# A change to a kernel

A Trainium2 kernel in raw Bass. Each change is traced through the code before it is run; then its result is given, and at the end why.

## The inputs

From the reference program:

~~~python
D_MODEL = 1024
BATCH = 1
SEQ = 256
DEPTH = 1
DEC_BATCH = 8
DEC_SEQ = 8
PAST_LEN = 2048
PAGE_SIZE = 128
N_META = 16
HEAD_DIM = 64
A_WIDTH = D_MODEL // 2
A_HEADS = A_WIDTH // HEAD_DIM
B_WIDTH = D_MODEL // 2
B_HEADS = B_WIDTH // HEAD_DIM
W_LORA = 64
A_LORA = 64
G_LORA = 128
A_PROJ = 3 * A_WIDTH + W_LORA + A_LORA + G_LORA
B_PROJ = 3 * B_WIDTH + B_HEADS
P_TOTAL = A_PROJ + B_PROJ + 2 * D_MODEL
N_GROUPS = 4
EXP_PER_GROUP = 8
N_EXPERTS = N_GROUPS * EXP_PER_GROUP
TOP_K_IN_GROUP = 2
EXPERT_FF = D_MODEL // 4
Q_BLOCK = 128
RMS_EPS = 1e-6
GN_EPS = 64e-5
NEG_INF = -1e30
kernel_name = 'rwkv7_fox_gated_hier_moe_step'
~~~

The reference program's inputs, by name, type and shape:

~~~text
x_prompt: float32 [1, 256, 1024]
x_sample: float32 [8, 8, 1024]
cache_k: float32 [1, 160, 128, 8, 64]
cache_v: float32 [1, 160, 128, 8, 64]
cache_logf: float32 [1, 160, 128, 8]
state_rwkv: float32 [1, 8, 8, 64, 64]
state_shift: float32 [1, 8, 1792]
page_table: int32 [8, 16]
meta_tokens: float32 [16, 1024]
ln1_w: float32 [1, 1024]
w_in: float32 [1, 1024, 5384]
rwkv_mu: float32 [1, 1792]
rwkv_w0: float32 [1, 512]
rwkv_w2: float32 [1, 64, 512]
rwkv_a0: float32 [1, 512]
rwkv_a2: float32 [1, 64, 512]
rwkv_g2: float32 [1, 128, 512]
rwkv_k_k: float32 [1, 512]
rwkv_k_a: float32 [1, 512]
rwkv_r_k: float32 [1, 8, 64]
rwkv_lnx_w: float32 [1, 512]
rwkv_lnx_b: float32 [1, 512]
fox_q_norm: float32 [1, 64]
fox_k_norm: float32 [1, 64]
fox_f_bias: float32 [1, 8]
proj_a: float32 [1, 512, 1024]
proj_b: float32 [1, 512, 1024]
w_out: float32 [1, 1024, 1024]
ln2_w: float32 [1, 1024]
router_grp: float32 [1, 1024, 4]
router_exp: float32 [1, 1024, 32]
exp_w1: float32 [1, 32, 1024, 256]
exp_w3: float32 [1, 32, 1024, 256]
exp_w2: float32 [1, 32, 256, 1024]
ln_f: float32 [1024]
~~~

## The kernel

This version passes the check below. Parts that the changes do not touch are left out, as marked.

~~~python
import math
import concourse.bass as bass
from concourse import mybir
from contextlib import ExitStack
DM, SEQ, NMETA, HD = 1024, 256, 16, 64
DB, DS = 8, 8
PAGE, NPAGES = 128, 16
AW = BW = DM // 2
NH = AW // HD
NPAIR = NH // 2
LORA, GL = 64, 128
AP_ = 3 * AW + 2 * LORA + GL
# ... lines 13 to 15 left out
NS = DB * DS
T = LP + NS
P = 128
# ... lines 19 to 28 left out
SLOTS, SLOT = 8, 2048
# ... lines 30 to 62 left out
def build(nc, A, O):
# ... lines 64 to 68 left out
    def S(name):
        if name not in sems:
            sems[name] = nc.alloc_semaphore(name=name)
        return sems[name]
# ... lines 73 to 76 left out
    with ctx:
        NF = 53000
        arena = ctx.enter_context(nc.sbuf_tensor("arena", [P, NF], f32))
        pt_row = ctx.enter_context(nc.sbuf_tensor("pt_row", [1, DB * NPAGES], i32))
        pt_col = ctx.enter_context(nc.sbuf_tensor("pt_col", [P, 1], i32))
        bank = [ctx.enter_context(nc.psum_tensor(f"bank{i}", [P, 512], f32)) for i in range(8)]
        slot = [arena[:, i * SLOT:(i + 1) * SLOT] for i in range(SLOTS)]
        full = [S(f"slot_full{i}") for i in range(SLOTS + 7)]
        keep = Space(arena, SLOTS * SLOT, NF)
# ... lines 86 to 105 left out
        tail = NF - 4 * SLOT
        wslot = slot + [arena[:, base + i * SLOT:base + (i + 1) * SLOT] for i in range(3)]
        wslot += [arena[:, tail + i * SLOT:tail + (i + 1) * SLOT] for i in range(4)]
        assert 3 * SLOT <= ATILES * ZC + NPAIR * T
        ln_row = A["ln_rows"]
# ... lines 111 to 137 left out
        def page_numbers(sp, s, b):
            return [sp.value_load(pt_row[0:1, bass.ds(b * NPAGES + 4 * (s % 4) + n, 1)], min_val=0,
                                  max_val=A["ck"].shape[0] - 1) for n in range(4)]
        def load_pages(sp, s, pages):
            src = A["ck"] if s < 4 else A["cv"]
            for n in range(4):
                sp.dma_start(slot[s][:, n * BW:(n + 1) * BW],
                             src[bass.ds(pages[n], 1)].rearrange("a p n -> (a p) n")).then_inc(full[s], 16)
        def merge_load(n):
            if n >= 12:
                return A["w_out"][n - 12]
            dd, part = divmod(n, 3)
            return A["w_proj"][dd] if part == 2 else A["w_gate"][2 * dd + part]
        def expert_load(sp, q, part, j):
            s = QE * part + j
            sp.dma_start(wslot[s], A["w_exp"][QE * q + j, part]).then_inc(full[s], 16)
        zslots = [(0, 1), (2, 3), (4, 5)]
        aslots = [6, 7, 0, 1, 2, 3, 4]
        with nc.Block("proj") as block:
            @block.sync
            def _(sp):
                sp.dma_start(xt[0:NMETA, 0, :], A["meta"]).then_inc(S("x_in0"), 16)
                sp.dma_start(xt[NMETA:P, 0, :], A["xp"][0:P - NMETA, :]).then_inc(S("x_in0"), 16)
                sp.dma_start(xt[:, 1, :], A["xp"][P - NMETA:2 * P - NMETA, :]).then_inc(S("x_in1"), 16)
                sp.dma_start(xt[0:NMETA, 2, :], A["xp"][2 * P - NMETA:SEQ, :]).then_inc(S("x_in2"), 16)
                sp.dma_start(xt[NMETA:ROWS[2], 2, :], A["xs"]).then_inc(S("x_in2"), 16)
                sp.dma_start(lnb, ln_row[0, :].partition_broadcast(P)).then_inc(S("ln_in"), 16)
                for c, pair in enumerate(zslots):
                    for half, s in enumerate(pair):
                        sp.dma_start(slot[s], A["w_zb"][c, half]).then_inc(full[s], 16)
                for c, s in enumerate(aslots):
                    if s < 6:
                        sp.wait_ge(S("zb_ps"), 3 * (s // 2) + 3)
                    sp.dma_start(slot[s], A["w_za"][c]).then_inc(full[s], 16)
# ... lines 172 to 177 left out
            def _(pool):
# ... lines 179 to 231 left out
                nc.gpsimd.dma_start(A["cn_dram"], cn_tm[NMETA:ROWS[2], :]).then_inc(S("cn_out"), 16)
                pool.wait_ge(S("cn_out"), 16)
                nc.gpsimd.dma_start(cn8, A["cn_dram"].rearrange("(b t) h -> t b h", t=DS)).then_inc(S("cn_in"), 16)
# ... lines 235 to 249 left out
            def _(act):
                ch = Chain(act, S("act_self"))
                act.dma_start(prm_rows[0:NPRM, :], A["prm"]).then_inc(S("prm_in"), 16)
                act.dma_start(wf, A["w_f"]).then_inc(S("wf_in"), 16)
                act.dma_start(shift_tm, A["shift"]).then_inc(S("shift_in"), 16)
                act.dma_start(qkn, A["qkn"].partition_broadcast(P)).then_inc(S("fp_in"), 16)
                act.dma_start(fb, A["fb"].partition_broadcast(P)).then_inc(S("fp_in"), 16)
                act.dma_start(pt_row[:, :], A["pt"]).then_inc(S("pt_in"), 16)
                act.dma_start(pt_col[:, :], A["pt"].rearrange("a n -> n a")).then_inc(S("pt_in"), 16)
# ... lines 259 to 265 left out
                for i, n in enumerate(ROWS):
                    act.wait_ge(S("xT_ps"), 2 * i + 2)
                    nc.scalar.activation(xnT[:, 4:8, i * P:i * P + n],
                                         bank[2 * i + 1][:, :].rearrange("p (k t) -> p k t", k=4)[:, :, 0:n],
                                         ACT.Copy).then_inc(S("xnT_b"), 1)
                for c in range(3):
                    for i, n in enumerate(ROWS):
                        q = 3 * c + i
                        act.wait_ge(S("zb_ps"), q + 1)
                        nc.scalar.activation(zb[0:n, i, c * BW:(c + 1) * BW], bank[q % 6][0:n, :],
                                             ACT.Copy).then_inc(S("zb_sb"), 1)
# ... lines 277 to 288 left out
                for j in range(1, ATILES, 2):
                    act.wait_ge(S("za_ps"), j + 1)
                    b = bank[j % 4]
                    nc.scalar.activation(za[:, j, 1:1 + LP], b[:, 0:LP], ACT.Copy)
                    nc.scalar.activation(za[:, j, 1 + LP:ZC].rearrange("p (b c) -> p b c", b=DB)[:, :, 1:],
                                         b[:, LP:T].rearrange("p (b c) -> p b c", b=DB), ACT.Copy)\
                        .then_inc(S("za_sb_odd"), 1)
                for i, n in enumerate(ROWS):
                    act.wait_ge(S("qkT_ps"), 2 * i + 2)
                    nc.scalar.activation(qkT[:, 4:8, i * P:i * P + n],
                                         bank[4 + (2 * i + 1) % 3][:, :].rearrange("p (k t) -> p k t", k=4)[:, :, 0:n],
                                         ACT.Copy).then_inc(S("qkT_b"), 1)
            @block.tensor
            def _(pe):
# ... lines 303 to 322 left out
                for c, pair in enumerate(zslots):
                    for s in pair:
                        ring.fills[s] += 1
                        pe.wait_ge(full[s], 16 * ring.fills[s])
                    for i, n in enumerate(ROWS):
# ... lines 328 to 330 left out
                        for k in range(KT):
                            w = slot[pair[k // 4]].rearrange("p (k n) -> p k n", k=4)
# ... lines 333 to 343 left out
                for c, s in enumerate(aslots):
                    ring.fills[s] += 1
                    pe.wait_ge(full[s], 16 * ring.fills[s])
                    w = slot[s].rearrange("p (k n) -> p k n", k=KT)
# ... lines 348 to 477 left out
        with nc.Block("fox") as block:
# ... lines 479 to 532 left out
            def _(act):
                with act.Fori(0, NPAIR) as g:
# ... lines 535 to 539 left out
                    for m, (e, i) in enumerate(cases):
                        nq, nk = NQ[i], NK[i]
                        act.wait_ge(S("fpt_ps"), g * C + m + 1)
                        if i < 2:
                            nc.scalar.activation(fpt[:, m, 0:i + 1, :], bank[6 + m % 2][:, 0:(i + 1) * P]
                                                 .rearrange("p (t q) -> p t q", q=P), ACT.Copy)\
                                .then_inc(S("fpt_sb"), 1)
                        else:
                            nc.scalar.activation(fpt[:, m, 0:2, 0:nq], bank[6 + m % 2][:, 0:2 * P]
                                                 .rearrange("p (t q) -> p t q", q=P)[:, :, 0:nq], ACT.Copy)
                            nc.scalar.activation(fpt[0:NMETA, m, 2, 0:nq], bank[6 + m % 2][0:NMETA, 2 * P:2 * P + nq],
                                                 ACT.Copy).then_inc(S("fpt_sb"), 1)
# ... lines 552 to 597 left out
        with nc.Block("rwkv_pre") as block:
            @block.sync
            def _(sp):
                sp.dma_start(lora, A["lora"]).then_inc(S("lora_in"), 16)
# ... lines 602 to 635 left out
            def _(act):
# ... lines 637 to 649 left out
                for g in range(NPAIR):
                    act.wait_ge(S("g_ps"), g + 1)
                    nc.scalar.activation(gate[:, g, :], bank[g][:, 0:T], ACT.Copy).then_inc(S("gate_sb"), 1)
# ... lines 653 to 746 left out
        with nc.Block("rwkv_pairs") as block:
            @block.sync
            def _(sp):
                sview = A["state"].rearrange("b (g h) v k -> g b v h k", h=2)
# ... lines 751 to 933 left out
            def _(act):
                with act.Fori(0, NPAIR) as g:
                    act.wait_ge(S("alT_ps"), g + 1)
                    nc.scalar.activation(rr[:, :, 0].rearrange("p j h k -> p j (h k)"), b3(0), ACT.Copy, scale=-1.0)\
                        .then_inc(S("al_sb"), 1)
                    act.wait_ge(S("vT_ps"), g + 1)
                    nc.scalar.activation(vtm, b3(1), ACT.Copy).then_inc(S("vtm_sb"), 1)
                    act.wait_ge(S("beT_ps"), g + 1)
                    nc.scalar.activation(betm, b3(0), ACT.Copy).then_inc(S("betm_sb"), 1)
                    act.wait_ge(S("keT_ps"), g + 1)
                    nc.scalar.activation(ketm, b3(1), ACT.Copy).then_inc(S("betm_sb"), 1)
                    act.wait_ge(S("bv_ps"), g + 1)
                    nc.scalar.activation(rr[:, :, 1], bank[2][:, 0:NT * P].rearrange("p (j h v) -> p j h v", j=NT, h=2),
                                         ACT.Copy, scale=-1.0).then_inc(S("bv_sb"), 1)
                    act.wait_ge(S("rw_free"), g + 1)
                    for n, (mt, m) in enumerate(((x2t, x2), (x1t, x1), (x2t, None))):
                        for h in range(2):
# ... lines 951 to 953 left out
                            nc.scalar.activation(mt[:, h], b3(6 + h), ACT.Copy).then_inc(S("sqt_sb"), 1)
                        if m is not None:
                            for h in range(2):
                                act.wait_ge(S("sq_ps"), g * 4 + 2 * n + h + 1)
                                nc.scalar.activation(m[:, h], b3(h), ACT.Copy).then_inc(S("sq_sb"), 1)
                    act.wait_ge(S("st_ps"), g + 2)
                    for h in range(2):
                        r = slice(h * HD, (h + 1) * HD)
                        nc.scalar.activation(s0bd[r, :, r], bank[0][r, :].rearrange("p (b v) -> p b v", b=DB), ACT.Copy)\
                            .then_inc(S("s0_sb"), 1)
                    act.wait_ge(S("wt_ps"), g + 1)
                    nc.scalar.activation(wt, b3(1), ACT.Copy).then_inc(S("wt_sb"), 1)
                    act.wait_ge(S("ox_ps"), g + 1)
                    nc.scalar.activation(otmp, bank[4][:, 0:T], ACT.Copy).then_inc(S("ox_sb"), 1)
                    for i, (lo, hi) in enumerate(((0, 4), (4, 8), (8, 9))):
                        act.wait_ge(S("so_ps"), g * 3 + i + 1)
                        nc.scalar.activation(sout[:, lo:hi, :], bank[5 + i][0:HD, 0:(hi - lo) * P]
                                             .rearrange("p (i t) -> p i t", t=P), ACT.Copy).then_inc(S("so_sb"), 1)
# ... lines 972 to 1014 left out
                    for c in range(NCH):
                        j, r, s = c // 8, slice(32 * (c % 8 // 2), 32 * (c % 8 // 2) + 32), c % 2
                        dve.wait_ge(S("u_ps"), g * NCH + c + 1)
                        nc.vector.scalar_tensor_tensor(out=um2[r, j, s, :], in0=bank[c % 2][r, 0:P],
                                                       scalar=cm2[r, s:s + 1], in1=xm2[r, j, s, :],
                                                       op0=mult, op1=add).then_inc(S("um_ready"), 1)
                        dve.wait_ge(S("s_ps"), g * NCH + c + 1)
                        for h in range(2):
                            d = slice(h * HD, (h + 1) * HD)
                            st = nc.vector.scalar_tensor_tensor(out=sbd[d, (c + 1) % 2, d], in0=sbd[d, c % 2, d],
                                                                scalar=ppend[d, c:c + 1], in1=bank[2 + c % 2][d, d],
                                                                op0=mult, op1=add)
                        st.then_inc(S("s_ready"), 1)
                    dve.wait_ge(S("us_ready"), g * 2 + 2)
                    ch(nc.vector.tensor_reduce(ut, us.rearrange("p b v -> p v b"), AX.X, add))
                    dve.wait_ge(S("uu_raw"), g + 1)
                    nc.vector.tensor_tensor(uu[:, 2, :], uu[:, 2, :], ut, add).then_inc(S("uu_ready"), 1)
                    dve.wait_ge(S("s_ready"), g * NCH + NCH)
                    for h in range(2):
                        d = slice(h * HD, (h + 1) * HD)
                        ch(nc.vector.tensor_copy(snew[d, 0, :], sbd[d, NCH % 2, d]))
                        ch(nc.vector.tensor_tensor(snew[d, 1:, :], s0bd[d, :, d], bc(ppend[d, NCH:], 2, HD), mult))
                        for q in range(2):
                            dve.wait_ge(S("sn_ps"), g * 2 + q + 1)
                            v = snew[d, 1 + 4 * q:5 + 4 * q, :]
                            ch(nc.vector.tensor_tensor(v, v, bank[6 + q][d, :].rearrange("p (b v) -> p b v", b=4)[:, :, d],
                                                       add))
                    dve.sem_inc(S("snew_ready"), 1)
                    dve.wait_ge(S("ocd_ps"), g + 1)
                    dve.wait_ge(S("ox_sb"), g + 1)
                    for j, n in enumerate(ROWS):
                        c = slice(j * P, j * P + n)
                        o = nc.vector.tensor_tensor(ar[:, AL, bass.ds(g, 1), c].rearrange("p a t -> p (a t)"),
                                                    bank[j][:, 0:n], otmp[:, c], add)
                        if j < NT - 1:
                            ch(o)
                    ch(o)
                    dve.sem_inc(S("o_ready"), 1)
                    assert ch.n == per, ch.n
        retire()
        low = Space(arena, base, base + ATILES * ZC)
        oo = low(NPAIR, T)
        osq = low(NPAIR, T)
        oT = lambda g: ar[:, AL, g, 0:T]
        with nc.Block("rwkv_post") as block:
            @block.tensor
            def _(pe):
                for g in range(NPAIR):
                    nc.tensor.matmul(bank[g][:, 0:T], headones, oT(g), start=True, stop=True)\
                        .then_inc(S("om_ps"), 1)
                for g in range(NPAIR):
                    pe.wait_ge(S("osq_ready"), g + 1)
                    nc.tensor.matmul(bank[4 + g][:, 0:T], headones, osq[:, g, :], start=True, stop=True)\
                        .then_inc(S("ov_ps"), 1)
            @block.scalar
            def _(act):
                for g in range(NPAIR):
                    act.wait_ge(S("oc_ready"), g + 1)
                    nc.scalar.activation(osq[:, g, :], oo[:, g, :], ACT.Square).then_inc(S("osq_ready"), 1)
                act.wait_ge(S("ov_ready"), 1)
                nc.scalar.activation(osq, osq, ACT.Sqrt).then_inc(S("ort_ready"), 1)
            @block.vector
            def _(dve):
                ch = Chain(dve, S("post_dve"))
                for g in range(NPAIR):
                    dve.wait_ge(S("om_ps"), g + 1)
                    nc.vector.scalar_tensor_tensor(out=oo[:, g, :], in0=bank[g][:, 0:T], scalar=-1.0 / HD, in1=oT(g),
                                                   op0=mult, op1=add).then_inc(S("oc_ready"), 1)
                dve.wait_ge(S("oc_ready"), 4)
                for g in range(NPAIR):
                    dve.wait_ge(S("ov_ps"), g + 1)
                    ch(nc.vector.tensor_scalar(osq[:, g, :], bank[4 + g][:, 0:T], 1.0 / HD, GN_EPS, mult, add))
                dve.sem_inc(S("ov_ready"), 1)
                dve.wait_ge(S("ort_ready"), 1)
                ch(nc.vector.reciprocal(f4(osq), f4(osq)))
                ch(nc.vector.tensor_tensor(oo, oo, osq, mult))
                for g in range(NPAIR):
                    ch(nc.vector.tensor_scalar(oo[:, g, :], oo[:, g, :], prm[:, LNW + g:LNW + g + 1],
                                               prm[:, LNB + g:LNB + g + 1], mult, add))
                ch(nc.vector.tensor_tensor(oo, oo, bonus, add))
# ... lines 1095 to 1128 stand in the diff
            return s[:, n * BW:(n + 1) * BW]
        with nc.Block("cache") as block:
            @block.sync
            def _(sp):
                sp.dma_start(vnew[:, 0, :], A_vs[0]).then_inc(S("vnew_in0"), 16)
                for b in range(1, DB):
# ... lines 1135 to 1152 stand in the diff
                ch = Chain(pool, S("cache_pool"))
                nc.gpsimd.indirect_dma_start(lfg, None, A["clf"], bass.IndirectOffsetOnAxis(ap=pt_col[:, 0:1], axis=0))\
                    .then_inc(S("lfg_in"), 16)
                ch(nc.gpsimd.memset(tri_key, 1.0))
                ch(nc.gpsimd.affine_select(out=tri_key, in_=tri_key, compare_op=ALU.is_gt, fill=0.0, base=0,
                                           pattern=[[-1, P]], channel_multiplier=1))
                ch(nc.gpsimd.memset(rsuf[:, DB * NPAGES * NH:], 0.0))
                pool.sem_inc(S("tri_ready"), 1)
                ch(nc.gpsimd.memset(qs, 0.0))
                pool.sem_inc(S("qs_zero"), 1)
                ch(nc.gpsimd.memset(hsel, 0.0))
                ch(nc.gpsimd.tensor_tensor(hs8, ident[:, 0:NH], ident[:, 32:32 + NH], add))
                for i in (2, 3):
                    ch(nc.gpsimd.tensor_tensor(hs8, hs8, ident[:, 32 * i:32 * i + NH], add))
# ... lines 1167 to 1178 stand in the diff
                lv = lfg.rearrange("p (k h) -> p k h", h=NH)
                for h in range(NH):
                    mm = nc.tensor.transpose(bank[h // 4][:, (h % 4) * P:(h % 4 + 1) * P], lv[:, :, h], ident)
                    if h % 4 == 3:
                        mm.then_inc(S("lfT_ps"), 1)
                for s in range(4):
                    for i in range(4):
                        mm = nc.tensor.matmul(bank[4 + s][32 * i:32 * i + 32, :], ident[:, 32 * s:32 * s + 32],
                                              q_all.rearrange("p b g c -> p (b g c)"), start=True, stop=True)
                    mm.then_inc(S("qs_ps"), 1)
                pe.wait_ge(S("tri_ready"), 1)
                pe.wait_ge(S("later_ready"), 1)
                for q in range(2):
                    nc.tensor.matmul(bank[2 + q][:, :], tri_key, lfT[:, 4 * q:4 * q + 4, :].rearrange("p h n -> p (h n)"),
                                     start=True, stop=False)
                    nc.tensor.matmul(bank[2 + q][:, :], ones, later[:, 4 * q:4 * q + 4, :].rearrange("p h n -> p (h n)"),
                                     start=False, stop=True).then_inc(S("rsuf_ps"), 1)
                def scores(b):
                    if b == 0:
                        pe.wait_ge(S("rsuf_sb"), 2)
                        pe.wait_ge(S("qs_sb"), 4)
                        pe.wait_ge(S("hsel_ready"), 1)
                    pe.wait_ge(S("kT_done"), 4 * b + 4)
                    for t in range(4):
                        e, d2 = divmod(t, 2)
                        for g in range(NPAIR):
# ... lines 1205 to 1211 stand in the diff
                        for i in range(4):
                            r = slice(32 * i, 32 * i + NH)
                            mm = nc.tensor.matmul(bank[i][32 * g:32 * g + 32, :], hsel[r, g, :], rsT[r, b % 2, :],
                                                  start=False, stop=True)
                    mm.then_inc(S("sco_ps"), 1)
                    if b:
                        pe.wait_ge(S("pn_sb"), b)
                    else:
                        pe.wait_ge(S("o_zero"), 1)
                    for g in range(NPAIR):
                        nc.tensor.matmul(bank[4][32 * g:32 * g + 2 * DS, 0:DS], q_all[:, b, g, :],
                                         knT[:, g, b * DS:(b + 1) * DS], start=True, stop=False)
                    for g in range(NPAIR):
                        mm = nc.tensor.matmul(bank[4][32 * g:32 * g + 2 * DS, 0:DS],
                                              newmask[:, b, 2 * g:2 * g + 2, :].rearrange("p h q -> p (h q)"),
                                              ident[0:DS, 0:DS], start=False, stop=True)
                    mm.then_inc(S("scn_ps"), 1)
                def turn_probs(b):
                    pe.wait_ge(S("exp_done"), 5 * b + 5)
                    for n in range(NPAGES):
                        mm = nc.tensor.matmul(bank[5 + n // 8][:, (n % 8) * NH * DS:(n % 8 + 1) * NH * DS],
                                              pp[:, n, :], valid,
                                              start=True, stop=True)
                        if n % 8 == 7:
                            mm.then_inc(S("pT_ps"), 1)
                    nc.tensor.matmul(bank[4][0:DS, 64:64 + NH * DS], pn, valid, start=True, stop=True)\
# ... lines 1238 to 1251 stand in the diff
                    pe.wait_ge(S("pn_sb"), b + 1)
                    pe.wait_ge(S(f"vnew_in{b % 2}"), 16 * (b // 2 + 1))
                    for g in range(NPAIR):
                        mm = nc.tensor.matmul(bank[7][32 * g:32 * g + 2 * DS, 0:P], pTn[:, 2 * DS * g:2 * DS * (g + 1)],
                                              vnew[:, b % 2, g * P:(g + 1) * P], start=False, stop=True)
# ... lines 1257 to 1264 stand in the diff
                for b in range(DB):
                    turn_probs(b)
                    if b < DB - 1:
                        scores(b + 1)
                    weigh(b)
                    turn_out(b)
            @block.scalar
            def _(act):
                for q in range(2):
                    act.wait_ge(S("lfT_ps"), q + 1)
                    nc.scalar.activation(lfT[:, 4 * q:4 * q + 4, :], bank[q][:, :].rearrange("p (h n) -> p h n", h=4),
                                         ACT.Copy).then_inc(S("lfT_sb"), 1)
                act.wait_ge(S("qs_zero"), 1)
                for s in range(4):
                    act.wait_ge(S("qs_ps"), s + 1)
                    nc.scalar.activation(qs.rearrange("p b (g s) c -> p b g s c", s=4)[:, :, :, s, 0:2 * DS],
                                         bank[4 + s][:, :].rearrange("p (b g c) -> p b g c", b=DB, g=NPAIR),
                                         ACT.Copy).then_inc(S("qs_sb"), 1)
                rv = rsuf[:, 0:DB * NPAGES * NH].rearrange("p (n h) -> p h n", h=NH)
                for q in range(2):
                    act.wait_ge(S("rsuf_ps"), q + 1)
                    nc.scalar.activation(rv[:, 4 * q:4 * q + 4, :], bank[2 + q][:, :].rearrange("p (h n) -> p h n", h=4),
                                         ACT.Copy).then_inc(S("rsuf_sb"), 1)
                for b in range(DB):
# ... lines 1289 to 1311 stand in the diff
                    nc.vector.transpose(rsT[:, b % 2, :].rearrange("p (n k) -> p n k", k=32), src)\
                        .then_inc(S("rsT_done"), 1)
                for m in (0, 1):
                    turn_keys(0, m)
                lt = later.rearrange("p h (b n) -> p (h b) n", n=NPAGES)
                lf_ = lfT.rearrange("p h (b n) -> p (h b) n", n=NPAGES)
                ch(nc.vector.memset(lt[:, :, NPAGES - 1], 0.0))
                dve.wait_ge(S("lfT_sb"), 2)
                for n in range(NPAGES - 2, -1, -1):
                    ch(nc.vector.tensor_tensor(lt[:, :, n], lt[:, :, n + 1], lf_[:, :, n + 1], add))
                dve.sem_inc(S("later_ready"), 1)
                for m in (2, 3):
                    turn_keys(0, m)
                dve.wait_ge(S("qs_sb"), 4)
                ch(nc.vector.memset(bank[4][:, 0:DS], 0.0))
                ch(nc.vector.memset(bank[7][:, 0:P], 0.0))
                dve.sem_inc(S("o_zero"), 1)
                dve.wait_ge(S("rsuf_sb"), 2)
                dve.wait_ge(S("tri_ready"), 1)
                turn_bias(0)
                def scale_out(b):
                    dve.wait_ge(S("att_ps"), b + 1)
                    nc.vector.tensor_scalar(osb, bank[7][:, 0:P], rs[:, b % 2:b % 2 + 1], None, mult)\
                        .then_inc(S("o_sb"), 1)
                def keep_out(b):
                    dve.wait_ge(S("oT_ps"), b + 1)
                    for e in range(2):
                        r = slice(e * HD, (e + 1) * HD)
                        o = nc.vector.tensor_copy(obT[r, :, LP + b * DS:LP + (b + 1) * DS],
                                                  bank[7][r, P:P + NH * DS].rearrange("p (g e q) -> p g e q",
                                                                                      g=NPAIR, e=2)[:, :, e, :])
                        if e == 0:
                            ch(o)
# ... lines 1345 to 1350 stand in the diff
                        ch(nc.vector.tensor_reduce(mx[:, i:i + 1], bank[i][:, :] if i < 4 else bank[4][:, 0:DS],
# ... lines 1352 to 1375 stand in the diff
                keep_out(DB - 1)
        retire()
        sp6 = Space(arena, base + ATILES * ZC + NPAIR * T, NF)
        h2 = sp6(NT, DM)
        mark6 = sp6.at
        mT = sp6(KT, T)
        xt6 = sp6(NT, DM)
        sga, sgb, tga, tgb = (sp6(2, T) for _ in range(4))
        mfills = cache_fills
        ND = DM // P
        WO = 12
        with nc.Block("merge") as block:
            @block.sync
            def _(sp):
                sp.dma_start(xt6[0:NMETA, 0, :], A["meta"]).then_inc(S("xr_in"), 16)
                sp.dma_start(xt6[NMETA:P, 0, :], A["xp"][0:P - NMETA, :]).then_inc(S("xr_in"), 16)
                sp.dma_start(xt6[:, 1, :], A["xp"][P - NMETA:2 * P - NMETA, :]).then_inc(S("xr_in"), 16)
                sp.dma_start(xt6[0:NMETA, 2, :], A["xp"][2 * P - NMETA:SEQ, :]).then_inc(S("xr_in"), 16)
                sp.dma_start(xt6[NMETA:ROWS[2], 2, :], A["xs"]).then_inc(S("xr_in"), 16)
                for n in range(SLOTS, WO + 4):
                    dd, part = divmod(n - SLOTS, 3)
                    sp.wait_ge(S("mg_ps"), 8 * dd + (2, 6, 8)[part])
                    sp.dma_start(slot[n % SLOTS], merge_load(n)).then_inc(full[n % SLOTS], 16)
                for j in range(QE):
                    dd, part = divmod(SLOTS + j, 3)
                    sp.wait_ge(S("mg_ps"), 8 * dd + (2, 6, 8)[part])
                    expert_load(sp, 0, 0, j)
            @block.tensor
            def _(pe):
                def have(n):
                    pe.wait_ge(full[n % SLOTS], mfills[n % SLOTS] + 16 * (n // SLOTS + 1))
                for d in range(ND):
                    b0 = 4 * (d % 2)
                    n = 3 * (d // 2) + d % 2
                    have(n)
                    if d >= 2:
                        pe.wait_ge(S("sgm_sb"), 2 * (d - 2) + 2)
                        pe.wait_ge(S("tg_sb"), 2 * (d - 2) + 2)
                    w = slot[n % SLOTS].rearrange("p (k a n) -> p k a n", k=KT, a=2)
                    for a in range(2):
                        for k in range(KT):
                            mm = nc.tensor.matmul(bank[b0 + a][:, 0:T], w[:, k, a, :], xnT[:, k, :],
                                                  start=(k == 0), stop=(k == KT - 1))
                        mm.then_inc(S("mg_ps"), 1)
                    n = 3 * (d // 2) + 2
                    have(n)
                    w = slot[n % SLOTS].rearrange("p (d a k n) -> p d a k n", d=2, a=2, k=4)
                    for a, src in enumerate((gate, obT)):
                        for k in range(4):
                            mm = nc.tensor.matmul(bank[b0 + 2 + a][:, 0:T], w[:, d % 2, a, k, :], src[:, k, :],
                                                  start=(k == 0), stop=(k == 3))
                        mm.then_inc(S("mg_ps"), 1)
                pe.wait_ge(S("m_ready"), ND)
                for k in range(KT):
                    n = WO + k // 2
                    if k % 2 == 0:
                        have(n)
                    w = slot[n % SLOTS].rearrange("p (k n) -> p k n", k=2)
                    for i, r in enumerate(ROWS):
                        for half in range(2):
                            mm = nc.tensor.matmul(bank[2 * i + half][0:r, :], mT[:, k, i * P:i * P + r],
                                                  w[:, k % 2, half * 512:(half + 1) * 512],
                                                  start=(k == 0), stop=(k == KT - 1))
                            if k == KT - 1:
                                mm.then_inc(S("ho_ps"), 1)
            @block.scalar
            def _(act):
                for d in range(ND):
                    b0 = 4 * (d % 2)
                    if d >= 2:
                        act.wait_ge(S("tg_sb"), 2 * (d - 2) + 2)
                    for a, sgx in enumerate((sga, sgb)):
                        act.wait_ge(S("mg_ps"), 4 * d + a + 1)
                        nc.scalar.activation(sgx[:, d % 2, :], bank[b0 + a][:, 0:T], ACT.Sigmoid)\
                            .then_inc(S("sgm_sb"), 1)
            @block.gpsimd
            def _(pool):
                for d in range(ND):
                    pool.wait_ge(S("tg_sb"), 2 * d + 2)
                    nc.gpsimd.tensor_tensor(mT[:, d, :], tga[:, d % 2, :], tgb[:, d % 2, :], add)\
# ... lines 1456 to 1497 left out
        with nc.Block("route") as block:
            @block.sync
            def _(sp):
                sp.dma_start(lnb2, ln_row[1, :].partition_broadcast(P)).then_inc(S("ln2_in"), 16)
                sp.dma_start(wr, A["w_r"]).then_inc(S("wr_in"), 16)
# ... lines 1503 to 1519 left out
            def _(act):
# ... lines 1521 to 1526 left out
                for i, n in enumerate(ROWS):
                    act.wait_ge(S("x2T_ps"), 2 * i + 2)
                    nc.scalar.activation(x2T[:, 4:8, i * P:i * P + n],
                                         bank[2 * i + 1][:, :].rearrange("p (k t) -> p k t", k=4)[:, :, 0:n],
                                         ACT.Copy).then_inc(S("x2T_b"), 1)
# ... lines 1532 to 1666 left out
        ofull = full[12:15]
# ... lines 1668 to 1672 left out
        with nc.Block("moe") as block:
            @block.sync
            def _(sp):
                for q in range(1, NQD):
# ... lines 1677 to 1680 left out
                    if q == OVQ - 1:
                        n_pass = sp.value_load(np_i[0:1, 0:1], min_val=1, max_val=MAXOV)
                        with sp.Fori(0, n_pass) as p:
                            e = sp.value_load(gop_i[0:1, bass.ds(p, 1)], min_val=0, max_val=NE - 1)
                            sp.wait_ge(S("o_free"), p + 1)
                            for part in range(3):
                                sp.dma_start(ow[part], A["w_exp"][bass.ds(e, 1), part]
                                             .rearrange("a p n -> (a p) n")).then_inc(ofull[part], 16)
            @block.tensor
            def _(pe):
# ... lines 1691 to 1704 left out
                def hidden(q):
# ... lines 1706 to 1708 left out
                    for k in range(KT):
                        part = k // 4
                        for j in range(QE):
                            s = QE * part + j
                            if k % 4 == 0:
                                pe.wait_ge(full[s], efills[s] + 16 * (q + 1))
# ... lines 1715 to 1730 left out
                def outputs(q):
# ... lines 1732 to 1740 left out
                    for half in range(2):
                        for f in range(2):
                            for j in range(QE):
                                s = 2 * QE + j
                                if half == 0 and f == 0:
                                    pe.wait_ge(full[s], efills[s] + 16 * (q + 1))
# ... lines 1747 to 1794 left out
                for q in range(NQD):
# ... lines 1796 to 1801 left out
                    if q == OVQ - 1:
                        scatter(q)
                        pe.wait_ge(S("hacc"), 6 * q + 6)
                        n_pass = pe.value_load(np_i[0:1, 0:1], min_val=1, max_val=MAXOV)
# ... lines 1806 to 1810 left out
            def _(act):
                def halves(src, dst, wait, done, v):
                    for half in range(2):
                        act.wait_ge(S(wait), v + half + 1)
                        nc.scalar.activation(dst(half), bank[src + half][:, :], ACT.Copy).then_inc(S(done), 1)
# ... lines 1816 to 1821 left out
                def overflow(p):
                    halves(0, xgh(0), "o_xg_ps", "o_xg_sb", p * 2)
                    act.wait_ge(S("o_gT_ps"), p + 1)
                    nc.scalar.activation(gT, bank[6][:, 0:NT * P].rearrange("p (i t) -> p i t", i=NT), ACT.Copy)\
# ... lines 1826 to 1829 left out
                    nc.scalar.activation(hT.rearrange("p f t -> p (f t)"), bank[3][:, 0:FF], ACT.Copy)\
# ... lines 1831 to 1833 left out
                for q in range(NQD):
# ... lines 1835 to 1843 left out
                    nc.scalar.activation(hT.rearrange("p f t -> p (f t)"), bank[3][:, 0:FF], ACT.Copy)\
# ... lines 1845 to 1849 left out
                    nc.scalar.activation(gT, bank[6][:, 0:NT * P].rearrange("p (i t) -> p i t", i=NT), ACT.Copy)\
                        .then_inc(S("gT_sb"), 1)
                    if q == OVQ - 1:
                        act.wait_ge(S("ys_ps"), 6 * q + 6)
                        n_pass = act.value_load(np_i[0:1, 0:1], min_val=1, max_val=MAXOV)
# ... lines 1855 to 1858 left out
            def _(dve):
# ... lines 1860 to 1906 left out
                for q in range(NQD):
# ... lines 1908 to 1915 left out
                    if q == OVQ - 1:
                        accumulate(q)
                        dve.wait_ge(S("hacc"), 6 * q + 6)
                        n_pass = dve.value_load(np_i[0:1, 0:1], min_val=1, max_val=MAXOV)
# ... lines 1920 to 1957 left out
def kernel(**inputs):
# ... lines 1959 to 1973 left out
    w13 = _np.concatenate([w1, w3], 3).transpose(0, 2, 1, 3).reshape(NE, P, 2, SLOT).transpose(0, 2, 1, 3)
    w2 = x["exp_w2"][0].reshape(NE, 2, P, DM).transpose(0, 2, 1, 3).reshape(NE, 1, P, SLOT)
    rows = [x["rwkv_mu"], x["rwkv_w0"], x["rwkv_a0"], x["rwkv_k_k"], x["rwkv_k_a"], x["rwkv_r_k"],
            x["rwkv_lnx_w"], x["rwkv_lnx_b"]]
    arrays = {
        "xp": x["x_prompt"][0], "xs": x["x_sample"].reshape(NS, DM), "meta": x["meta_tokens"],
        "w_zb": w_zb.reshape(3, 2, P, SLOT), "w_za": w_za.reshape(ATILES // 2, P, SLOT),
        "w_f": w_in[:, AP_ + 3 * BW:g0].reshape(KT, P, NH).transpose(1, 0, 2),
        "w_gate": w_gate.reshape(DM // P, P, SLOT), "w_proj": w_proj.reshape(DM // (2 * P), P, SLOT),
        "w_out": x["w_out"][0].reshape(4, 2, P, DM).transpose(0, 2, 1, 3).reshape(4, P, SLOT),
# ... lines 1984 to 1990 left out
        "pt": x["page_table"].reshape(1, DB * NPAGES),
        "ck": x["cache_k"][0].reshape(-1, PAGE, BW), "cv": x["cache_v"][0].reshape(-1, PAGE, BW),
        "clf": x["cache_logf"][0].reshape(-1, PAGE * NH),
# ... lines 1994 to 2000 left out
    A, O, maps = {}, {}, {}
    for n, a in arrays.items():
        a = _np.ascontiguousarray(a)
        maps["in_" + n] = a
        A[n] = nc.dram_tensor("in_" + n, a.shape, _mybir.dt.from_np(a.dtype), kind="ExternalInput").ap()
    for n, s in outs.items():
        O[n] = nc.dram_tensor("out_" + n, s, _mybir.dt.float32, kind="ExternalOutput").ap()
    A["cn_dram"] = nc.dram_tensor("cn_dram", (NS, NH), _mybir.dt.float32, kind="Internal").ap()
    build(nc, A, O)
# ... lines 2010 to 2017 left out
~~~

## The check

Each version is built for the chip and then run in the instruction-level simulator with its race detector on. The run must end, and the outputs must be finite and agree with the reference within bounds. A version can fail by a data race, a semaphore race, a deadlock, NaN or inf, wrong values, a read of memory that it has not written, or a refusal by the build. The simulator fills memory that was never written with NaN and refuses most reads of bytes that still belong to an earlier tile. The race detector takes semaphore waits and drains, with what follows from them, as order. Queue order serves between TensorE's matmuls and transposes, except in the row-tile case below; on another engine it does not order a compute instruction's write after an earlier compute instruction's read, whatever the distance. It also counts as data races, when nothing orders them, two engines on one PSUM bank and 32-partition quadrant, reads included; two matmuls from different row tiles of one tiling mode into one bank and quadrant; and two Pool instructions in which different Q7 cores both read or both write the same 16 partitions, the cores being counted from each operand's start partition. A wait on an engine's compute instruction covers its earlier compute instructions. Most reads of SBUF or PSUM bytes last written under another tensor's name are refused, padding included.

## Change 1, to the kernel above

~~~diff
--- before.py
+++ after.py
@@ -1095,34 +1095,30 @@
                 ch(nc.vector.tensor_tensor(gate, gate, oo, mult))
         retire()
         sp5 = Space(arena, base + ATILES * ZC + NPAIR * T, NF)
-        lfg = sp5(PAGE * NH)
         rsuf = sp5(DB * NPAGES * NH + 32 - NH)
-        tri_key = sp5(P)
-        kT = sp5(2 * NH, NPAGES * 32)
+        kT = [sp5(2 * NH, NPAGES * 32) for _ in range(2)]
         rsT = sp5(2, NPAGES * 32)
         hsel = sp5(NPAIR, 32)
         hs8 = sp5(NH)
         qs = Space(arena, base, base + ATILES * ZC)(DB, 2 * NH, 32)
         mark_pp = sp5.at
         pp = sp5(NPAGES, PAGE)
+        pT = sp5(NPAGES, NH * DS)
         pre = Space(arena, mark_pp, sp5.at)
         lfT, later = (pre(NH, DB * NPAGES) for _ in range(2))
+        lfg = pre(PAGE * NH)
+        osb = sp5(P)
+        tri_key = osb
         pn = sp5(DS)
-        pT = sp5(NPAGES, NH * DS)
         pTn = sp5(NH * DS, parts=DS)
-        osb = sp5(P)
         vnew = sp5(2, BW, parts=DS)
         mx, nm, sums, rs = (sp5(n) for n in (5, 1, 5, 2))
-        NVX = 3
-        vslot = slot[4:8] + [sp5(SLOT) for _ in range(NVX)]
-        NV = len(vslot)
-        vpool = [S(f"v_full{i}") for i in range(NV)]
+        vpool = [S(f"v_full{m}") for m in range(4)]
         valid = ident.rearrange("p (g c) -> p g c", g=NPAIR)[:, :, 0:2 * DS]
         first_fill = [16 * (1 + (s in aslots)) if s < 6 else 16 for s in range(SLOTS)]
-        kneed = lambda b, s: first_fill[s] + 64 * (b + 1)
-        def vfull(k):
-            return (full[4 + k], first_fill[4 + k] + 64) if k < 4 else (vpool[k % NV], 64 * (k // NV + (k % NV >= 4)))
-        cache_fills = [kneed(DB - 1, s) for s in range(4)] + [vfull(s)[1] for s in range(4)]
+        kneed = lambda b, m: first_fill[m] + 64 * (b + 1)
+        vneed = lambda b, m: (vpool[m], 64 * b) if b else (full[4 + m], first_fill[4 + m] + 64)
+        cache_fills = [kneed(DB - 1, m) for m in range(4)] + [first_fill[4 + m] + 64 for m in range(4)]
         def page_load(eng, dst, src, page, sem):
             eng.dma_start(dst, src[bass.ds(page, 1)].rearrange("a p n -> (a p) n")).then_inc(sem, 16)
         def page_part(s, n):
@@ -1135,18 +1131,17 @@
                     if b >= 2:
                         sp.wait_ge(S("att_ps"), b - 1)
                     sp.dma_start(vnew[:, b % 2, :], A_vs[b]).then_inc(S(f"vnew_in{b % 2}"), 16)
-                    pages = []
                     for m in range(4):
-                        pages += [sp.value_load(pt_row[0:1, b * NPAGES + 4 * m + n:b * NPAGES + 4 * m + n + 1])
-                                  for n in range(4)]
+                        pages = [sp.value_load(pt_row[0:1, b * NPAGES + 4 * m + n:b * NPAGES + 4 * m + n + 1])
+                                 for n in range(4)]
                         sp.wait_ge(S("kT_done"), 4 * (b - 1) + m + 1)
                         for n in range(4):
-                            page_load(sp, page_part(slot[m], n), A["ck"], pages[4 * m + n], full[m])
+                            page_load(sp, page_part(slot[m], n), A["ck"], pages[n], full[m])
                 for n in range(4):
                     sp.wait_ge(S("kT_done"), 4 * (DB - 1) + n + 1)
                     sp.dma_start(slot[n], merge_load(n)).then_inc(full[n], 16)
                 for n in range(4, SLOTS):
-                    sp.wait_ge(S("pv_ps"), max(k for k in range(4 * DB) if k % NV == n - 4) + 1)
+                    sp.wait_ge(S("pv_ps"), 4 * (DB - 1) + n - 3)
                     sp.dma_start(slot[n], merge_load(n)).then_inc(full[n], 16)
             @block.gpsimd
             def _(pool):
@@ -1167,12 +1162,13 @@
                 ch(nc.gpsimd.tensor_copy(hsel[:, :, 0:2 * DS].rearrange("p g (e q) -> p g e q", e=2),
                                          bc(hs8.rearrange("p (g e) -> p g e", e=2), 3, DS)))
                 pool.sem_inc(S("hsel_ready"), 1)
-                for k in range(4, 4 * DB):
-                    pages = [pool.value_load(pt_row[0:1, 4 * k + n:4 * k + n + 1]) for n in range(4)]
-                    if k >= NV:
-                        pool.wait_ge(S("pv_ps"), k - NV + 1)
-                    for n in range(4):
-                        page_load(nc.gpsimd, page_part(vslot[k % NV], n), A["cv"], pages[n], vpool[k % NV])
+                for b in range(1, DB):
+                    for m in range(4):
+                        pages = [pool.value_load(pt_row[0:1, b * NPAGES + 4 * m + n:b * NPAGES + 4 * m + n + 1])
+                                 for n in range(4)]
+                        pool.wait_ge(S("pv_ps"), 4 * (b - 1) + m + 1)
+                        for n in range(4):
+                            page_load(nc.gpsimd, page_part(slot[4 + m], n), A["cv"], pages[n], vpool[m])
             @block.tensor
             def _(pe):
                 pe.wait_ge(S("lfg_in"), 16)
@@ -1205,7 +1201,7 @@
                             j = 4 * g + 2 * e + d2
                             for i in range(4):
                                 r = slice(32 * i, 32 * i + 32)
-                                nc.tensor.matmul(bank[i][32 * g:32 * g + 32, :], qs[r, b, j, :], kT[r, j, :],
+                                nc.tensor.matmul(bank[i][32 * g:32 * g + 32, :], qs[r, b, j, :], kT[b % 2][r, j, :],
                                                  start=(t == 0), stop=False)
                     pe.wait_ge(S("rsT_done"), b + 1)
                     for g in range(NPAIR):
@@ -1238,14 +1234,16 @@
                         .then_inc(S("pn_ps"), 1)
                 def weigh(b):
                     pe.wait_ge(S("pT_sb"), 2 * b + 2)
+                    if b:
+                        pe.wait_ge(S("ob_out"), b)
                     for n in range(NPAGES):
-                        k = 4 * b + n // 4
+                        m = n // 4
                         if n % 4 == 0:
-                            pe.wait_ge(*vfull(k))
+                            pe.wait_ge(*vneed(b, m))
                         for g in range(NPAIR):
                             mm = nc.tensor.matmul(bank[7][32 * g:32 * g + 2 * DS, 0:P],
                                                   pT[:, n, 2 * DS * g:2 * DS * (g + 1)],
-                                                  page_part(vslot[k % NV], n % 4)[:, g * P:(g + 1) * P],
+                                                  page_part(slot[4 + m], n % 4)[:, g * P:(g + 1) * P],
                                                   start=(n == 0), stop=False)
                         if n % 4 == 3:
                             mm.then_inc(S("pv_ps"), 1)
@@ -1257,8 +1255,6 @@
                     mm.then_inc(S("att_ps"), 1)
                 def turn_out(b):
                     pe.wait_ge(S("o_sb"), b + 1)
-                    if b:
-                        pe.wait_ge(S("ob_out"), b)
                     nc.tensor.matmul(bank[7][:, P:P + NH * DS], osb, valid, start=True, stop=True)\
                         .then_inc(S("oT_ps"), 1)
                 scores(0)
@@ -1289,23 +1285,25 @@
                     act.wait_ge(S("nm_ready"), b + 1)
                     if b:
                         act.wait_ge(S("sums_used"), b)
-                        act.wait_ge(S("pn_ps"), b)
                     for i in range(5):
                         src, dst = ((bank[i][:, :].rearrange("p (n k) -> p n k", k=32), pp[:, :, 32 * i:32 * i + 32])
                                     if i < 4 else (bank[4][:, 0:DS], pn))
                         nc.scalar.activation(dst, src, ACT.Exp, bias=nm[:, 0:1], accum_out=sums[:, i:i + 1])\
                             .then_inc(S("exp_done"), 1)
-                    act.wait_ge(S("pT_ps"), 2 * b + 1)
-                    nc.scalar.activation(pT[:, 0:8, :].rearrange("p n c -> p (n c)"), bank[5][:, :], ACT.Copy)\
-                        .then_inc(S("pT_sb"), 1)
+                    for q in range(2):
+                        act.wait_ge(S("pT_ps"), 2 * b + q + 1)
+                        nc.scalar.activation(pT[:, 8 * q:8 * q + 8, :].rearrange("p n c -> p (n c)"), bank[5 + q][:, :],
+                                             ACT.Copy).then_inc(S("pT_sb"), 1)
+                    act.wait_ge(S("pn_ps"), b + 1)
+                    nc.scalar.activation(pTn, bank[4][0:DS, 64:64 + NH * DS], ACT.Copy).then_inc(S("pn_sb"), 1)
             @block.vector
             def _(dve):
                 ch = Chain(dve, S("cache_dve"))
                 def turn_keys(b, m):
                     dve.wait_ge(full[m], kneed(b, m))
-                    if b and m == 0:
-                        dve.wait_ge(S("sco_ps"), b)
-                    nc.vector.transpose(kT[:, :, 128 * m:128 * m + 128].rearrange("p j (n k) -> p n j k", n=4),
+                    if b >= 2 and m == 0:
+                        dve.wait_ge(S("sco_ps"), b - 1)
+                    nc.vector.transpose(kT[b % 2][:, :, 128 * m:128 * m + 128].rearrange("p j (n k) -> p n j k", n=4),
                                         slot[m].rearrange("p (n j k) -> p n j k", n=4, k=32)).then_inc(S("kT_done"), 1)
                 def turn_bias(b):
                     src = bass.AP(rsuf.tensor, rsuf.offset + b * NPAGES * NH, [rsuf.ap[0], [NH, NPAGES], [1, 32]])
@@ -1345,6 +1343,8 @@
                     ch(o)
                     dve.sem_inc(S("ob_out"), 1)
                 for b in range(DB):
+                    if b < DB - 1:
+                        turn_keys(b + 1, 0)
                     dve.wait_ge(S("sco_ps"), b + 1)
                     dve.wait_ge(S("scn_ps"), b + 1)
                     for i in range(5):
@@ -1352,24 +1352,19 @@
                                                    AX.X, vmax))
                     ch(nc.vector.tensor_reduce(nm, mx, AX.X, vmax))
                     nc.vector.tensor_scalar(nm, nm, -1.0, None, mult).then_inc(S("nm_ready"), 1)
+                    if b < DB - 1:
+                        turn_keys(b + 1, 1)
                     if b:
                         scale_out(b - 1)
-                    if b < DB - 1:
-                        turn_keys(b + 1, 0)
-                        turn_keys(b + 1, 1)
-                    if b:
-                        keep_out(b - 1)
                     dve.wait_ge(S("exp_done"), 5 * b + 5)
                     ch(nc.vector.tensor_reduce(rs[:, b % 2:b % 2 + 1], sums, AX.X, add))
                     dve.sem_inc(S("sums_used"), 1)
                     ch(nc.vector.reciprocal(rs[:, b % 2:b % 2 + 1], rs[:, b % 2:b % 2 + 1]))
-                    dve.wait_ge(S("pT_ps"), 2 * b + 2)
-                    nc.vector.tensor_copy(pT[:, 8:16, :].rearrange("p n c -> p (n c)"), bank[6][:, :])\
-                        .then_inc(S("pT_sb"), 1)
-                    dve.wait_ge(S("pn_ps"), b + 1)
-                    nc.vector.tensor_copy(pTn, bank[4][0:DS, 64:64 + NH * DS]).then_inc(S("pn_sb"), 1)
                     if b < DB - 1:
                         turn_keys(b + 1, 2)
+                    if b:
+                        keep_out(b - 1)
+                    if b < DB - 1:
                         turn_keys(b + 1, 3)
                         turn_bias(b + 1)
                 scale_out(DB - 1)
~~~

### Trace

1. The hunks, in diff order.
- Layout: `lfg` moves into `pre`. `kT` becomes two tiles. `pT` now follows `pp`, inside the overlay range. `osb` and `tri_key` are one tile. The `NVX` slots go; `vpool` has 4 semaphores; `kneed` and `vneed` replace the old counts.
- Sync: page registers are read per `m`. The merge loads of slots 4..7 wait `pv_ps` 29..32.
- Pool: V loads go to `slot[4 + m]` for b = 1..7.
- PE scores: reads `kT[b % 2]`.
- PE weigh: gains `ob_out`, uses `vneed` and `slot[4 + m]`. `turn_out` loses `ob_out`.
- ACT: copies banks 5 and 6 and the `pTn` part of bank 4; the `pn_ps` wait moves.
- DVE: `turn_keys` waits one batch later; its order in the loop changes; the `pT` and `pTn` copies leave.

2. Overlay size. `pp` is 16·128 = 2048 floats and `pT` is 16·64 = 1024, so `pre` spans 3072. `lfT` and `later` take 1024 each, and `lfg` takes 128·8 = 1024: 3072 exactly. The end is met, not crossed.

3. Total space. New `sp5`: 1048 + 16384 + 1024 + 128 + 8 + 2048 + 1024 + 128 + 8 + 64 + 1024 + 13 = 22901 floats. The old sum is 22005, the three extra slots included. Growth is 896 floats, 3584 bytes per partition. `base` stands in lines left out, so the distance to `NF` cannot be formed. With T = 336 and ZC = 345 the space starts at base + 4830 + 1344, so `base` must be at most 23925, that is, `keep` at most 7541 floats. The visible large keepers (`xnT` 2688, `obT` 1344) come to 4032. Nothing printed shows an overrun.

4. Can `pT` overwrite `lfg` too soon? The PE waits `lfg_in` 16, then transposes `lv`. ACT writes `pT` only after `pT_ps` 1, a later matmul on the PE. The Trainium skill's PSUM page says matmuls start and complete in program order, so those reads are over. `pp` over `lfT` and `later` has the chain `later_ready`, `rsuf_ps`, `rsuf_sb`, `scores(0)`, `nm_ready`.

5. Can `osb` overwrite `tri_key`? Its readers are the two matmuls before `rsuf_ps`. `scale_out(0)` waits `att_ps` 1, far later on the PE queue. Pool's writes of it precede `tri_ready`, which the PE awaited. The pair is ordered.

6. V fills. For b = 0, `vneed` is `full[4 + m]` at first_fill + 64, the old value. For b = 1, Pool waits `pv_ps` m + 1 and issues four loads of 16 on `vpool[m]`; the PE waits 64. For b = 2 Pool waits `pv_ps` 5 + m, which follows the PE's wait for 64, so two fills never share a count. For b = 7 the need is 448 = 7·64. The merge load of slot 4 waits 29, the end of b = 7, m = 0; slot 7 waits 32. `cache_fills` for the upper slots is still first_fill + 64, so the later counts agree.

7. K fills and two `kT` tiles. Loop b writes `kT[(b + 1) % 2]`, last read by `scores(b - 1)`, which raises `sco_ps` to b. `turn_keys(b + 1, 0)` waits `sco_ps` ≥ b once b + 1 ≥ 2. For b = 1 it waits 1, so `scores(0)` has finished with `kT[0]`. Parts 1..3 come later on DVE behind that wait. The `kT_done` order is still m = 0, 1, 2, 3, so 4·b + 4 and sync's 4·(b - 1) + m + 1 keep their meaning. `rsT[(b + 1) % 2]` is rewritten after `sco_ps` b + 1.

8. Does the early `turn_keys(b + 1, 0)` deadlock, since sync waits `att_ps` before the K loads? Loop 0 needs K of batch 1; sync has no `att_ps` wait there. Loop 1 needs K of batch 2, behind `att_ps` 1, that is, `weigh(0)`. Before it the PE runs `scores(1)`, which needs `kT_done` 8 and `rsT_done` 2, both from DVE loop 0, and `pn_sb` 1 from ACT loop 0. `weigh(0)` needs `pT_sb` 2 and `vnew_in0`. None depends on DVE loop 1. At b = 4, `att_ps` 4 means `weigh(3)`, which needs `ob_out` 3: `keep_out(2)`, in loop 3. It also needs V of batch 3, loaded after `pv_ps` 9..12 of `weigh(2)`. The PE's earlier `turn_out(2)` needs `o_sb` 3, given in loop 3. No cycle appears.

9. The rest of a DVE loop. In loop 1, `scale_out(0)` gives `o_sb` 1, the PE runs `turn_out(0)`, then `turn_probs(1)` needs `exp_done` 10. ACT gives that from `nm_ready` 2 and `sums_used` 1. `keep_out(0)` waits `oT_ps` 1, already enabled. In loop 7 `keep_out(6)` gives `ob_out` 7, which `weigh(7)` waits for; `scale_out(7)` and `keep_out(7)` follow the loop. It ends.

10. Bank 7. The old DVE `pT_sb` increment came after `keep_out(b - 1)` and so kept `weigh(b)` off its read. Is that protection lost? `pe.wait_ge(S("ob_out"), b)` now stands before the first matmul of `weigh`, and `turn_out(b)` follows on the same queue. `scale_out` reads before `o_sb`, which `turn_out` awaits. No concurrent bank 7 pair remains.

11. Banks 4, 5, 6. `turn_probs(b + 1)` waits for the next exps, which follow both copies on ACT; `weigh(b)` also awaited `pT_sb` 2b + 2. The `pTn` copy reads bank 4 after `pn_ps`; `scores(b + 1)` waits `pn_sb` b + 1 before writing it, and DVE reads it after `scn_ps`. ACT reading PSUM and writing SBUF is legal.

12. Overwrites by ACT. The dropped `pn_ps` b wait is replaced by `pn_ps` b + 1 at the end of the prior loop, before the next `pp` and `pn` writes. `pT` and `pTn` of batch b + 1 are written after `pT_ps` and `pn_ps` of `turn_probs(b + 1)`, behind `weigh(b)` on the PE.

13. `osb` and `rs` on DVE. `scale_out(b)` writes `osb` after `keep_out(b - 1)` waited `oT_ps` b, so the PE's read is done. `rs[:, b % 2]` is rewritten two loops later, past the same wait, which follows `o_sb`. `nm` is rewritten after `exp_done` covered ACT's reads.

14. Weighing. No printed line leads to a race, a cycle or a wrong count. The riskiest new access is `weigh(b)` on bank 7 against `keep_out(b - 1)`, closed by the moved `ob_out` wait; next is the rewrite of `kT`, closed by `sco_ps` ≥ b. The remaining doubt is the unseen `base`, with 3.5 KiB of growth. The forecast is a pass.

Verdict before the run: it passes the check (chance of passing: 87 in 100).

### Result

The version passed the check. It also gave the right result on a Trainium2 chip.

## Why change 1 passed

A near version failed with a data race:

~~~text
PsumBankConflict: PSUM bank conflict (core 0): PE WRITE(bank7) and the earlier DVE READ(bank7) both use PSUM bank 7, partitions 0-31, and nothing orders them: the earlier instruction is DVE instruction #745 and engine PE is only synchronized with DVE instructions through #742.
Prior Instruction I-6610 : DVE TensorCopy wait:S[oT_ps]>=7 out=[dt.float32@arena_set+21492:[[53000, 64], [336, 4], [1, 8]]] in=[dt.float32@bank7_set+128:[[512, 64], [16, 4], [1, 8]]]  update:S[cache_dve]++1
[cut]
~~~

From that version to this one:

~~~diff
--- before.py
+++ after.py
@@ -1235,4 +1235,6 @@
                 def weigh(b):
                     pe.wait_ge(S("pT_sb"), 2 * b + 2)
+                    if b:
+                        pe.wait_ge(S("ob_out"), b)
                     for n in range(NPAGES):
                         m = n // 4
@@ -1254,6 +1256,4 @@
                 def turn_out(b):
                     pe.wait_ge(S("o_sb"), b + 1)
-                    if b:
-                        pe.wait_ge(S("ob_out"), b)
                     nc.tensor.matmul(bank[7][:, P:P + NH * DS], osb, valid, start=True, stop=True)\
                         .then_inc(S("oT_ps"), 1)
~~~

The easiest place to break was bank 7 at the last batch. `keep_out(b - 1)` on DVE reads `bank7` at columns 128 and up, while `weigh(b)` has PE write columns 0 to 127. The columns are disjoint, but the checker and the Trainium skill's PSUM page both count bank and 32-partition quadrant, so the two need an order.

In the kernel before the change, DVE gave the second `pT_sb` increment after `keep_out(b - 1)`, so `pe.wait_ge(S("pT_sb"), 2 * b + 2)` covered the read. Now ACT gives both increments. For b below 7, `scores(b + 1)` still waits for `turn_keys(b + 1, 3)`, which follows `keep_out(b - 1)` on DVE. `weigh(7)` has no such `scores`.

The near version had the `ob_out` wait only in `turn_out`, after `weigh`. Its message names a TensorCopy with `wait:S[oT_ps]>=7`, which is the first copy of `keep_out(6)`. The PE write is likely the first matmul of `weigh(7)`. PE was synchronized only through #742, likely `scale_out(6)`, and the copy is #745. Moving `pe.wait_ge(S("ob_out"), b)` to the head of `weigh` makes PE wait for 7 there.

The trace in hindsight. The forecast was right. Step 10 decided it: it saw that the DVE `pT_sb` increment had guarded bank 7 and closed the gap with the moved `ob_out` wait, the very line the near version lacks there. It did not add that only `weigh(7)` depends on it, since `scores(b + 1)` covers the earlier batches. Recounted: 22901 and 22005 floats, growth 3584 bytes, V needs up to 448, merge waits 29 to 32. Step 3 rested on left-out lines for `base`; the run settles that the space fits. The run also settles steps 8 and 9, where no cycle was found.

To carry over. When a PSUM evacuation moves from one engine to another, list which earlier reads on the old engine its semaphore also covered. Then check the last trip, where the next batch's waits are missing, for two engines on one bank and quadrant even at disjoint columns.
